# A change to a kernel

A Trainium2 kernel in raw Bass. Each change is traced through the code before it is run; then its result is given, and at the end why.

## The inputs

From the reference program:

~~~python
D_MODEL = 1024
BATCH = 1
SEQ = 256
DEPTH = 2
CHUNK = 64
D_PLE = 256
N_EVEN = (DEPTH + 1) // 2
N_ODD = DEPTH // 2
D_FF = 2816
A_HEADS = 8
A_KV_HEADS = 2
A_GROUP = A_HEADS // A_KV_HEADS
A_HEAD_DIM = 64
A_WIDTH = A_HEADS * A_HEAD_DIM
A_KV_WIDTH = A_KV_HEADS * A_HEAD_DIM
A_WINDOW = 128
A_PREV_CHUNKS = A_WINDOW // CHUNK
B_WIDTH = 512
B_BLOCKS = 8
B_BLOCK = B_WIDTH // B_BLOCKS
B_CONV = 4
RG_C = 8.0
AB_PROJ = A_WIDTH + 2 * A_KV_WIDTH + 2 * B_WIDTH
C_HEADS = 8
C_HEAD_DIM = 128
C_WIDTH = C_HEADS * C_HEAD_DIM
C_CONV = 4
C_PROJ = 4 * C_WIDTH + 2 * C_HEADS
DN_ALPHA = (2.0 * DEPTH) ** 0.25
DN_BETA = (8.0 * DEPTH) ** -0.25
LN_EPS = 1e-5
NORM_EPS = 1e-6
NEG = -1e30
GRID_W = 64
CTX_LEN = 256
HEAD_DIM = 64
A_GROUP_2 = A_HEADS // A_KV_HEADS
B_HEADS = 8
NA_ROWS = 8
NA_COLS = 16
Q_BLOCK = 128
ROPE_THETA = 10000.0
MLA_HEADS = 16
MLA_Q_LORA = 768
MLA_KV_LORA = 256
MLA_NOPE_DIM = 64
MLA_ROPE_DIM = 32
MLA_V_DIM = 64
CONV_WIDTH = 3
N_MOD = 6
EPS = 1e-6
def setup_inputs(seed=0):
    out = dict(first_inputs(seed))
    for name, value in second_inputs(seed + 1).items():
        if name != "x":
            out[name + "_2"] = value
    return out
def setup_inputs(seed=0):
    import zlib
    import numpy as np
    out = dict(_drawn_inputs(seed))
    spreads = {}
    factors = {'ple_bg': 8.0,
     'a_sinks': 8.0,
     'b_conv_b': 5.25,
     'b_ba': 8.0,
     'b_bx': 8.0,
     'c_norm_g': 8.0,
     'ctx_2': 5.83,
     'l0_q_gain_2': 8.0,
     'l0_k_gain_2': 8.0,
     'l0_rpb_2': 27.446,
     'l0_ln1_b_2': 2.795,
     'l0_conv_b_2': 8.0,
     'l0_ln2_b_2': 2.795,
     'l1_cq_gain_2': 8.0,
     'l1_ckv_gain_2': 8.0,
     'l1_w_uq_2': 5.629,
     'l1_ln1_b_2': 2.929,
     'l1_conv_b_2': 36.611,
     'l1_ln2_b_2': 2.867}
    for name, (base, spread) in spreads.items():
        noise = np.random.default_rng([zlib.crc32(name.encode()), seed]).standard_normal(out[name].shape)
        drawn = base * np.exp(spread * noise) if base else spread * noise
        out[name] = jnp.asarray(drawn.astype(out[name].dtype))
    for name, factor in factors.items():
        out[name] = (out[name] * factor).astype(out[name].dtype)
    return out
~~~

## The kernel

This version passes the check below. Parts that the changes do not touch are left out, as marked.

~~~python
from contextlib import ExitStack
import numpy as np
import concourse.bass as bass
from concourse import mybir
F32 = mybir.dt.float32
F32R = mybir.dt.float32r
ACT = mybir.ActivationFunctionType
ALU = mybir.AluOpType
AX = mybir.AxisListType
P = 128
D = 1024
KC = D // P
T = 256
F = 2816
NT = F // P
NPAIR = NT // 2
# ... lines 17 to 24 left out
STREAM = [
    ("ffn1_0", 3 * NPAIR), ("ab_in", 7), ("alibi", 2), ("ab_out", 4), ("ffn2_0", 3 * NPAIR),
    ("ple_p_0", 1), ("ple_g_0", 4),
    ("ffn1_1", 3 * NPAIR), ("c_g", 1), ("c_k", 4), ("c_v", 4), ("c_q", 4), ("c_z", 4), ("c_out", 4), ("ffn2_1", 3 * NPAIR),
    ("ple_p_1", 1), ("ple_g_1", 4),
    ("ada_0", 24), ("ada_1", 24), ("l0_in", 9), ("rpb", 2), ("l0_out", 4),
    ("l0_ffn", 2 * NPAIR + 12), ("l1_in", 5), ("l1_uq", 6), ("l1_ukv", 2), ("l1_out", 4), ("l1_ffn", 3 * NPAIR),
]
ROW = {}
_n = 0
for _name, _count in STREAM:
    ROW[_name] = _n
# ... lines 37 to 53 left out
CONSTS = [("ident", 128), ("mean", 128), ("ones", 128), ("mean64", 128), ("rot", 128),
          ("cosA", T), ("sinA", T), ("cosM", T), ("sinM", T),
          ("after", 128), ("upto", 128), ("upto64", 64), ("minus16", 64), ("in32", 64), ("in64", 64), ("ident64", 64),
          ("sum4", 32)]
CCOL = {}
_n = 0
for _name, _count in CONSTS:
    CCOL[_name] = _n
# ... lines 62 to 74 stand in the diff
       "l1_in": {0: 2, 1: 2, 2: 2, 3: 2, 4: 1}, "l1_uq": dict.fromkeys(range(6), 2), "l1_ukv": {0: 8, 1: 8},
       "l1_out": dict.fromkeys(range(4), 2)}
SPLIT = {"ab_in": [0, 1, 2, 3, 4, 5], "ab_out": [0, 1, 2, 3], "ple_g_0": [0, 1, 2, 3], "ple_g_1": [0, 1, 2, 3],
         **{name: [0, 1, 2, 3] for name in ("c_k", "c_v", "c_q", "c_z", "c_out")}}
LOADS = []
FREED = []
FIRST = {}
AT = {}
ADA_AT = []
ADA_BANK = ([0, 1, 2, 3, 5] + [6, 7, 3] + [6, 7, 6, 7, 6] + [6, 7, 3] + [6, 7, 6, 7, 6] + [6, 7, 3] + [3] * 16
            + [6, 7, 3] + [6, 7, 6, 7, 6])
TILES = []
TAKEN = []
TILE0 = {}
# ... lines 89 to 104 stand in the diff
            t0, load = len(TILES), n0
            for k in range(NPAIR):
                slots = [load, load + 1]
                LOADS.extend(ROW[name] + 2 * k + j for j in range(2))
                FREED.extend(("wl", t0 + 5 * k + 3 + j) for j in range(2))
                load += 2
                if k % 2 == 0:
                    LOADS.append(ROW[name] + 2 * NPAIR + k // 2)
                    FREED.append(("wl", t0 + 5 * min(k + 1, NPAIR - 1) + 5))
                    down = load
                    load += 1
                for half in range(2):
                    for j in range(2):
                        TILES.append((slots[j], False, half))
                        TAKEN.append(("gu", NT * ffn + 2 * k + half + 1))
                proj += 1
                TILES.append((down, True, k % 2))
                TAKEN.append(("pj", proj))
            for j in range(2):
                for k in range(NPAIR):
                    if k % 2 == 0:
                        LOADS.append(ROW[name] + 2 * NPAIR + 6 + k // 2)
                        FREED.append(("wl", t0 + (5 + j) * NPAIR + min(k + 1, NPAIR - 1) + 1))
                        down = load
                        load += 1
                    proj += 1
                    TILES.append((down, True, k % 2))
                    TAKEN.append(("pj", proj))
            assert load == len(LOADS) == n0 + count
# ... lines 134 to 147 stand in the diff
        if j0 == 0:
            FIRST[name] = n0
            TILE0[name], RAW0[name] = len(TILES), raw
        for j in range(j0, j0 + count):
            AT[name, j] = n0 + j - j0
            LOADS.append(ROW[name] + j)
            if j in SPLIT.get(name, ()):
                for half in range(2):
                    proj += 1
                    TILES.append((AT[name, j], name == "ab_out", half))
                    TAKEN.append(("pj", proj))
                FREED.append(("wl", len(TILES)))
            elif name in ("alibi", "rpb"):
                FREED.append(("scored", 2 * (j + 1) if name == "alibi" else 12 + 4 * (j + 1)))
            else:
# ... lines 163 to 170 stand in the diff
LNS = ["ffn1_0", "ab", "ffn2_0", "ffn1_1", "c", "ffn2_1", "l0_1x", "l0_1c", "l0_2x", "l0_2c", "l1_1", "l1_2"]
Z0 = {"ffn1_0": 0, "ab": 8, "ffn2_0": 16, "ffn1_1": 24, "c": 32, "ffn2_1": 40, "l0_1x": 48, "l0_1c": 56, "l0_2": 64,
      "l1_1": 80, "l1_2": 88}
# ... lines 174 to 179 left out
LN_COLS = ["l0_1", "l0_2", "l1_1"]
X_MADE = ["ffn1_0", "ffn2_0", "ffn1_1", "ffn2_1", "l1_2"]
LN_AB = {"ffn2_0": ("ab", 2), "ffn2_1": ("c", 10)}
X_AFTER = {"ffn1_0": "ab", "ab": "ffn2_0", "ffn2_0": "ple0", "ffn1_1": "c", "c": "ffn2_1", "ffn2_1": "ple1",
           "l0_1x": "l0_x", "l0_1c": "l0_c", "l1_1": "l1"}
FFN_LN = {"ffn1_0": "ffn1_0", "ffn2_0": "ffn2_0", "ffn1_1": "ffn1_1", "ffn2_1": "ffn2_1", "l1": "l1_2"}
ZIN = {k: i + 1 for i, k in enumerate(["ffn1_0", "ab", "ffn2_0", "ffn1_1", "c", "ffn2_1", "even", "l0_x", "l0_c",
                                       "odd", "l1"])}
XSPLITS = ["ffn1_0", "ab", "ab2", "ffn2_0", "ple0", "ffn1_1", "c", "c2", "ffn2_1", "ple1", "l0_x", "l0_c", "l1"]
ATT = [("ab", 8), ("e", 32), ("f", 16), ("m", 32)]
ATT0 = {"ab": 0, "e": 4, "f": 20, "m": 28}
# ... lines 191 to 201 left out
def build_program(nc, wstream, params, consts, xin, cin, pin, wab, out):
    with ExitStack() as top:
# ... lines 204 to 221 left out
        XH = put("XH", [8192])
        X, H = put("X", [2, KC, T], over=("XH", 0)), put("H", [2, KC, T], over=("XH", 16384))
        xc = put("xc", [2, KC, 2, T], F32R, ("XH", 0))
        xc_whole = put("xc_whole", [2, KC, 2, T], over=("XH", 0))
        Z = put("Z", [2, KC, T])
        big = put("big", [17408])
        wh = put("wh", [NB, KC, P], F32R, ("big", 0))
        wl = put("wl", [NB, KC, P], F32R, ("big", 24576))
# ... lines 230 to 288 left out
        signal = {"wl": low_part, "pj": proj_done, "gu": gate_up_done, "dn": down_done, "ada": ada_done,
                  "raw": raw_done, "scored": scored}
# ... lines 291 to 302 left out
        def tile_of(i):
            n, down, half = TILES[i]
            if down:
                return slot(n).rearrange("p (j c m) -> p j c m", j=2, m=P)[:, half, :, :]
# ... lines 307 to 310 left out
        def act_high(i):
            act.wait_ge(*loaded(TILES[i][0]))
            if PREV[i] is not None:
                name, value = TAKEN[PREV[i]]
                act.wait_ge(signal[name], value)
            act.activation(parts_of(i)[0], tile_of(i), ACT.Copy).then_inc(high_part, 1)
        def dve_low(i):
            hi, lo = parts_of(i)
            dve.wait_ge(high_part, i + 1)
            dve.tensor_tensor(lo, tile_of(i), hi.bitcast(F32), ALU.subtract).then_inc(low_part, 1)
        def act_xhigh(src):
            for c in range(0, KC, 2):
                act.activation(xs[:, c:c + 2, 0, :], src[:, c:c + 2, :], ACT.Copy).then_inc(x_high, 1)
# ... lines 324 to 359 left out
        ada = {"mm": 0, "copied": 0}
        def pe_ada(n):
            for _ in range(n):
# ... lines 363 to 367 left out
                if c == 0:
                    pe.wait_ge(*loaded(ADA_AT[a]))
# ... lines 370 to 415 left out
        def ln_half(name):
            return LN_HALF.get(name, 0)
        def ln_banks(name):
            return LN_BANKS.get(name, (4, 5))
# ... lines 420 to 464 left out
        def dve_pair(name, q, count=None):
            j = ln_half(name)
            dve.wait_ge(z_done, Z0[name] + 2 * q + 2 if count is None else count)
# ... lines 468 to 509 left out
        def dve_x(name):
            dve.wait_ge(z_gained, 8 * LNS.index(name) + 8)
            for c in range(KC):
                dve.tensor_scalar(X[:, 0, c, :], Z[:, 0, c, :], pcol(LN_GB[name][1], c), None, ALU.add).then_inc(x_done, 1)
# ... lines 514 to 525 left out
        def dve_layer_norm(name, ahead=()):
            for t in ahead[0:1]:
# ... lines 528 to 532 left out
            for t in ahead[1:2]:
# ... lines 534 to 539 left out
            if name in X_AFTER:
                dve_modulated_low(name, 1)
            dve_scaled(name, 3)
# ... lines 543 to 564 stand in the diff
            dve_gained(name, 1)
            dve_gained(name, 2)
            dve_low_of_gained(name, 1)
# ... lines 568 to 575 stand in the diff
            dve_scaled(name, 1)
            dve_scaled(name, 2)
            dve_modulated_low(name, 1)
            dve_scaled(name, 3)
            dve_modulated_low(name, 2)
            dve_modulated_low(name, 3)
# ... lines 582 to 597 left out
        def act_x_high(name, c):
# ... lines 599 to 601 left out
            else:
                g, b = ln_cols(name, c)
                act.wait_ge(z_normed, 4 * LN_LATE.index(name) + c // 2 + 1)
# ... lines 605 to 617 stand in the diff
            act_ada(ada_mms)
        def act_moments(name):
            for q in range(4):
# ... lines 621 to 625 left out
        def act_scale(name, halves=slice(0, 1)):
            if name in X_AFTER.values():
                act.wait_ge(x_high, x_parts(name) + 4)
            act.activation(Z[:, halves, :, :], X[:, halves, :, :], ACT.Copy, scale=ALPHA).then_inc(z_scaled, 1)
# ... lines 630 to 660 left out
        def pe_ffn(f, name):
            i0 = TILE0[name]
            def three(out, wi, x_hi, x_lo, c, start):
                w = BUF[wi]
                pe.matmul(out, wh[:, w, c, :], x_hi, start=start, stop=False, skip_group_check=True)
                pe.matmul(out, wl[:, w, c, :], x_hi, start=False, stop=False, skip_group_check=True)
# ... lines 667 to 694 left out
            pe.wait_ge(ada_copied, ada["mm"] // KC)
            down(0)
            for t in range(2, NT):
# ... lines 698 to 704 stand in the diff
            if src is not None:
                act_xhigh(src)
            def hidden(t):
                n, k, gate = NT * f + t, t % 4, ps[:, 4 + t % 4, 0:T]
                act.wait_ge(gate_up_done, n + 1)
                if conv is None:
                    act.activation(sg[:, k, :], gate, ACT.Silu).then_inc(silu_done, 1)
                else:
                    v = NT * (f - 4) + t
                    act.activation(cg[:, k, :], gate, ACT.Identity, scale=pcol(f"l{conv}_cw", NT + t),
                                   bias=pcol(f"l{conv}_cb", t)).then_inc(conv_mid, 1)
                    act.wait_ge(conv_side, 2 * v + 2)
                    act.activation(sg[:, k, :], cg[:, k, :], ACT.Silu).then_inc(silu_done, 1)
                act.wait_ge(hidden_done, n + 1)
                act.activation(hh[:, t % 2, :], hT[:, k, :], ACT.Copy).then_inc(hidden_high, 1)
            act_ada(copies)
            for i in range(ahead, 5):
                act_high(i0 + i)
            hidden(0)
            if name == "l1":
                act_residual("l1_1")
            else:
                if src is None:
                    act_residual_of_gained(name)
                else:
                    act_scale(name)
            act_high(i0 + 5)
            for t in range(1, NT):
# ... lines 733 to 742 stand in the diff
            def hidden(t):
                n, k = NT * f + t, t % 4
                gate, up = ps[:, 4 + k, 0:T], ps[:, 4 + k, T:2 * T]
                if conv is not None:
                    v = NT * (f - 4) + t
                    dve.wait_ge(conv_mid, v + 1)
                    dve.scalar_tensor_tensor(cg[:, k, 1:T], gate[:, 0:T - 1], pcol(f"l{conv}_cw", t), cg[:, k, 1:T],
                                             ALU.mult, ALU.add).then_inc(conv_side, 1)
                    dve.wait_ge(conv_side, 2 * v + 1)
                    dve.scalar_tensor_tensor(cg[:, k, 0:T - 1], gate[:, 1:T], pcol(f"l{conv}_cw", 2 * NT + t),
                                             cg[:, k, 0:T - 1], ALU.mult, ALU.add).then_inc(conv_side, 1)
                dve.wait_ge(silu_done, n + 1)
                dve.tensor_tensor(hT[:, k, :], sg[:, k, :], up, ALU.mult).then_inc(hidden_done, 1)
                dve.wait_ge(hidden_high, n + 1)
                dve.tensor_tensor(hl[:, t % 2, :], hT[:, k, :], hh[:, t % 2, :].bitcast(F32),
                                  ALU.subtract).then_inc(hidden_low, 1)
            for i in range(ahead, 5):
                dve_low(i0 + i)
            hidden(0)
            dve_low(i0 + 5)
            for t in range(1, NT):
# ... lines 764 to 769 stand in the diff
            dve.wait_ge(z_scaled, ZIN[name])
            for c in range(KC):
                if c % 2 == 0:
                    dve.wait_ge(*((down_bank, 3 * min(f, 4) + c // 2 + 1) if c < 6 else
                                  (down_done, NT * (min(f, 4) + 1))))
                y, z = ps[:, c // 2, (c % 2) * T:(c % 2 + 1) * T], Z[:, 0, c, :]
                dve.scalar_tensor_tensor(z, y, coef(c), z, ALU.mult, ALU.add).then_inc(z_done, 1)
                if c % 2 and name in FFN_LN:
                    dve_pair(FFN_LN[name], c // 2)
        def pe_raw_tiles(section, first, n_tiles, kc, rhs, N, bank, per_slot=2, M=P):
            for t in range(n_tiles):
                n = AT[section, first + t // per_slot]
# ... lines 782 to 796 left out
        def dve_softplus(use, src, sign, dst, tmp, tmp2):
            vdone(dve.tensor_scalar(dst, src, sign, None, ALU.mult))
# ... lines 799 to 845 left out
        def dve_attention(A, beside=()):
            n, G, base = A["n"], A["G"], ATT0[A["name"]]
            K = 1024 // G
            for i in range(n + 3):
                if i < n:
# ... lines 851 to 853 left out
                    top_ = dve.tensor_reduce(nm, ps[:, b0:b0 + 2, :].rearrange("p b (h k) -> p (b h) k", k=K), AX.X,
# ... lines 855 to 910 left out
        ab_y = put("ab_y", [8, T], over=("X", 8192))
# ... lines 912 to 920 left out
        lru_v = Steps(sem("lru_vector"), ["nsink", "c4", "conv", "cubic", "gelu", "la", "neg", "ix", "u", "y"])
        lru_a = Steps(sem("lru_scalar"), ["square", "tanh"] + [("gate", k) for k in range(8)] + ["a", "tanh_la", "root"])
        lru_p = sem("lru_gate_matmul")
        def ab_scores(i, banks):
            qt, hp = i // 2, i % 2
            n = FIRST["alibi"] + qt
# ... lines 927 to 941 left out
        att_ab = dict(name="ab", n=4, G=4, scores=ab_scores, pb=ab_pb, pt=ab_pt,
# ... lines 943 to 945 left out
        def pe_mixer_ab():
            t0 = TILE0["ab_in"]
            def bank(u):
                if 4 <= u < 12:
                    pe.wait_ge(ab_out_v, u - 3)
                elif u >= 12:
                    pe.wait_ge(ab_out_a, u - 11)
                return u % 4
            pe_two_tiles(t0, 0, 1, x_parts("ab"))
            pe_tile(t0 + 2, 2)
            pe.wait_ge(ada_copied, ada["mm"] // KC)
            pe_ada(8)
            for t in range(3, 12):
# ... lines 959 to 961 left out
                if t == 10:
                    pe.wait_ge(in_wab, 16)
                    pe.wait_ge(ada_copied, ada["mm"] // KC)
                    pe.wait_ge(*lru_v.at("conv"))
# ... lines 966 to 968 left out
            pe.wait_ge(*x_normed("ffn1_0"))
            pe_raw_tiles("ab_in", 6, 1, KC, lambda c: X[:, 0, c, :], T, lambda t: bank(12))
            w = slot(AT["ab_in", 6]).rearrange("p (c m) -> p c m", c=KC)
            pe_tokens(w[:, :, P:2 * P], KC, lambda c, tt: X[:, 0, c, tt * P:(tt + 1) * P], 2, P, lambda tt: bank(13 + tt))
# ... lines 973 to 976 left out
            for c in range(KC):
                i = TILE0["ab_out"] + c
                pe.wait_ge(x_low, 4 * XSPLITS.index("ab2") + c // 2 + 1)
                pe.wait_ge(low_part, i + 1)
                for o in range(KC):
                    y, w = ps[:, o // 2, (o % 2) * T:(o % 2 + 1) * T], BUF[i]
                    pe.matmul(y, wh[:, w, o, :], xs[:, c, 0, :], start=(c == 0 and o % 2 == 0), stop=False,
                              skip_group_check=True)
                    pe.matmul(y, wl[:, w, o, :], xs[:, c, 0, :], start=False, stop=False, skip_group_check=True)
# ... lines 986 to 988 left out
        def act_mixer_ab():
            t0 = TILE0["ab_in"]
            act_high(t0 + 2)
            act.wait_ge(*x_normed("ffn1_0"))
            act.dma_start(ab_w[:, :, :], wab).then_inc(in_wab, 16)
            act_scale("ab")
# ... lines 995 to 1016 left out
            act.wait_ge(*raw_tile("ab_in", 0))
            act.activation(ab_k[:, :], row(0), ACT.Copy).then_inc(ab_out_a, 1)
            for tt in range(2):
                act.wait_ge(*raw_tile("ab_in", 1 + tt))
# ... lines 1021 to 1029 left out
            t1 = TILE0["ab_out"]
            act.wait_ge(o_copied, 4)
            for q in range(4):
# ... lines 1033 to 1037 left out
                act.activation(xs[:, c, 0, :], ab_y[:, c, :], ACT.Copy).then_inc(x_high, 1)
                if q < 2:
                    act_high(t1 + 2 * q)
# ... lines 1041 to 1046 stand in the diff
                dve.tensor_scalar(ab_nsink, pcol("sink", 0, 8), -1.0, None, ALU.mult).then_inc(*lru_v("nsink"))
                dve.tensor_scalar(ab_hba, pcol("b_ba", 0, 4), 0.5, None, ALU.mult)
                dve.tensor_scalar(ab_hbx, pcol("b_bx", 0, 4), 0.5, None, ALU.mult)
                dve_softplus(0, pcol("b_lam", 0, 4), -1.0, ab_sp, ab_e1, ab_e2)
                dve.tensor_scalar(ab_c4, ab_sp, -4.0, None, ALU.mult).then_inc(*lru_v("c4"))
            def convolve(t):
                xt = ab_xb[:, t, :]
                vdone(dve.tensor_scalar(xt, ab_bx[:, t, 0:T], pcol("b_cw", t), pcol("b_cb", t), ALU.mult, ALU.add))
                for tap in range(1, 4):
# ... lines 1056 to 1059 left out
                    elif t == 3:
                        s.then_inc(*lru_v("conv"))
# ... lines 1062 to 1065 left out
            for t in range(12):
                if t + 2 < 12:
                    dve_low(t0 + t + 2)
                if t == 0:
                    dve_x("ffn1_0")
# ... lines 1071 to 1110 left out
            t1, k = TILE0["ab_out"], 4 * XSPLITS.index("ab2")
            for q in range(4):
# ... lines 1113 to 1118 left out
                    dve_low(t1 + 2 * q + 1)
                if q == 2:
                    dve_low(t1 + 4)
# ... lines 1122 to 1127 stand in the diff
                zc = Z[:, 0, c, :]
                dve.tensor_tensor(zc, zc, ps[:, c // 2, (c % 2) * T:(c % 2 + 1) * T], ALU.add).then_inc(z_done, 1)
                if c % 2:
                    dve_pair("ab", c // 2)
        def dve_add_branch(section, name, t, coef, half=0):
            if t == 0:
                dve.wait_ge(z_scaled, ZIN[{"l0_1x": "even", "l0_1c": "even", "l1_1": "odd"}.get(name, name)])
            if section in SPLIT:
                dve.wait_ge(*tile_done(TILE0[section] + t))
            else:
                dve.wait_ge(*raw_tile(section, 8 * half + t))
            z = Z[:, half, t, :]
            dve.scalar_tensor_tensor(z, row(t % 4), coef, z, ALU.mult, ALU.add).then_inc(z_done, 1)
        ple_pp, ple_th = (put(n, [8, T], over=(b, 8192)) for n, b in (("ple_pp", "X"), ("ple_th", "Z")))
# ... lines 1142 to 1158 left out
        def pe_ple(i):
            t0 = TILE0[f"ple_g_{i}"]
# ... lines 1161 to 1169 left out
        def act_ple(i, after):
            t0 = TILE0[f"ple_g_{i}"]
# ... lines 1172 to 1184 left out
        def dve_ple(i):
            t0 = TILE0[f"ple_g_{i}"]
# ... lines 1187 to 1191 left out
            for t in range(8):
# ... lines 1193 to 1198 left out
                dve.scalar_tensor_tensor(X[:, 0, t, :], ple_th[:, t, :], 0.5, X[:, 0, t, :], ALU.mult,
                                         ALU.add).then_inc(x_ple, 1)
        c_q, c_k, c_v = (put(n, [8, T], over=(b, 8192)) for n, b in (("c_q", "X"), ("c_k", "Z"), ("c_v", "H")))
        KB, Kd = put("c_KB", [8, 2, P], over=("H", 0)), put("c_Kd", [8, 2, P], over=("X", 0))
        c_eg, eD = put("c_eg", [8, T], over=("free", 0)), put("c_eD", [2, 8, CH], over=("free", 8192))
        c_small = put("c_small", [216], over=("free", 12288))
        P0, PT0, c_z = (put(n, s, over=("big", o)) for n, s, o in
                        (("c_P0", [2, 8, CH], 16384), ("c_PT0", [2, 8, CH], 20480), ("c_z", [8, T], 16384)))
# ... lines 1207 to 1212 left out
        V, nWT, c_ksq, c_o = put("c_V", [8, 2, P], over=("H", 8192)), KB, H[:, 0], c_k
# ... lines 1214 to 1228 left out
        c_tile = lambda t: (c_k, c_v, c_q)[t // 8][:, t % 8, :]
# ... lines 1230 to 1236 left out
        both = lambda *names: [(n, g) for n in names for g in G2]
        c_inv_p = Steps(sem("c_inverse_tensor"), both("kk", "L", "P1", "PT1", "Y1", "P2", "PT2", "Y2", "P3", "Y3", "T", "M1",
                                                      "X1", "T2", "M2", "X2"))
        c_inv_v = Steps(sem("c_inverse_vector"), both("LT", "PT0", "P0", "Y0", "Y1", "Y2", "L32", "Y3", "Ya", "Yb"))
        c_inv_a = Steps(sem("c_inverse_scalar"), both("L", "P1", "PT1", "P2", "PT2", "P3", "T", "M1", "T2", "M2"))
# ... lines 1242 to 1257 left out
        def pe_mixer_c():
            t0 = TILE0["c_k"]
# ... lines 1260 to 1278 left out
            def flipped(name, src, waits, bank):
# ... lines 1280 to 1348 left out
            pe.wait_ge(*x_normed("ffn1_1"))
            pe.wait_ge(*loaded(FIRST["c_g"]))
# ... lines 1351 to 1356 left out
            pe.wait_ge(ada_copied, ada["mm"] // KC)
# ... lines 1358 to 1361 left out
            pe.matmul(ps[:, 5, 16:32], const("after"), g_g, start=True, stop=True).then_inc(*c_gate_p("cum"))
# ... lines 1363 to 1392 left out
            for g in G2:
                chunk_products(4 + 2 * g, g, c_k).then_inc(*c_inv_p(("kk", g)))
# ... lines 1395 to 1458 left out
            chunk_products(2, 0, c_q).then_inc(c_att_p, 1)
# ... lines 1460 to 1466 left out
            chunk_products(2, 1, c_q).then_inc(c_att_p, 1)
# ... lines 1468 to 1477 left out
            pe.wait_ge(ada_copied, ada["mm"] // KC)
# ... lines 1479 to 1487 left out
            for t in range(8):
                if t >= 4:
                    pe.wait_ge(z_done, Z0["c"] + t - 3)
                if t == 3:
                    pe.wait_ge(ada_copied, ada["mm"] // KC)
                pe_tile(TILE0["c_out"] + t, t % 4, k if t == 0 else None)
        def act_mixer_c():
# ... lines 1495 to 1501 left out
            def square_k(k):
                act.wait_ge(c_silu, 2 * k + 2)
                act.activation(flat(c_ksq, k), flat(c_k, k), ACT.Square).then_inc(c_squared, 1)
# ... lines 1505 to 1530 left out
            act.wait_ge(*x_normed("ffn1_1"))
# ... lines 1532 to 1648 left out
            def z_tile(t):
                act.wait_ge(*tile_done(t0 + 24 + t))
                act.activation(c_z[:, t, :], row(t % 2), ACT.Silu if t < 6 else ACT.Copy).then_inc(c_z_a, 1)
# ... lines 1652 to 1671 left out
            for k in range(4):
                act.activation(flat(c_q, k), flat(c_q, k), ACT.Square, scale=(P * 1e-6) ** 0.5).then_inc(c_qsq, 1)
# ... lines 1674 to 1692 left out
            for k in range(4):
                if k == 1:
                    act.activation(c_z[:, 6:8, :], c_z[:, 6:8, :], ACT.Silu).then_inc(*c_o_a("z67"))
                act.wait_ge(*c_o_v.at(f"z{k}"))
# ... lines 1697 to 1702 stand in the diff
                x, y = row(t % 2), c_tile(t)
                dve.wait_ge(c_tap, t + 1)
                for back in range(1, 4):
# ... lines 1706 to 1756 left out
            def decayed_q(k):
                dve.wait_ge(c_silu, 24)
                dve.tensor_tensor(flat(c_eg, k), flat(c_eg, k), flat(c_q, k), ALU.mult).then_inc(c_qg, 1)
# ... lines 1760 to 1762 left out
            def gated_o(k):
                pair = flat(c_o, k)
                dve.scalar_tensor_tensor(pair, pair, pcol("c_ng"), flat(c_z, k), ALU.mult,
# ... lines 1766 to 1772 left out
            dve_x("ffn1_1")
# ... lines 1774 to 1777 left out
            dve.wait_ge(*raw_tile("c_g", 0))
# ... lines 1779 to 1930 left out
            for t in range(8):
                dve_add_branch("c_out", "c", t, 1.0)
                if t % 2:
# ... lines 1934 to 1939 stand in the diff
        e_xh, e_xl = put("e_xh", [2, KC, T], F32R, ("big", 32768)), put("e_xl", [2, KC, T], F32R, ("H", 0))
        e_yh, e_yl = put("e_yh", [2, 8, T], F32R, ("big", 0)), put("e_yl", [2, 8, T], F32R, ("big", 32768))
# ... lines 1942 to 1959 left out
        def act_slot_high(s):
# ... lines 1961 to 1965 left out
            elif s >= 2:
                before, k = E_SLOTS[s - 2]
                act.wait_ge(raw_done, FREED[FIRST[before] + k][1])
# ... lines 1969 to 1977 left out
        def pe_slot_tile(s, half, b, hi, lo, ready=None, before=0, N=2 * T):
            w_hi, w_lo = slot_parts(s)
            m = slice(half * P, (half + 1) * P)
# ... lines 1981 to 2229 left out
        def pe_both_ffn():
# ... lines 2231 to 2254 left out
            def last_down(j, k):
                i = B0 + NPAIR * j + k
                pe.wait_ge(low_part, i + 1)
                pe.wait_ge(f_low, NPAIR * j + k + 1)
# ... lines 2259 to 2380 left out
        def dve_both_ffn():
# ... lines 2382 to 2456 left out
            for m in range(1, 2 * NPAIR):
# ... lines 2458 to 2466 left out
                if k == 0:
# ... lines 2468 to 2471 left out
                    dve.wait_ge(*tile_done(B0 + NPAIR - 1))
# ... lines 2473 to 2489 left out
            dve.wait_ge(*tile_done(B0 + 2 * NPAIR - 1))
# ... lines 2491 to 2519 left out
        def pe_odd_mixer():
            pe.wait_ge(h_made, KC)
            half, both = lambda c: H[:, 0, c, :], lambda c: H[:, :, c, :]
# ... lines 2523 to 2534 left out
            pe_raw_tiles("l1_in", 0, 6, KC, half, T, bank_cq)
# ... lines 2536 to 2538 left out
            pe_raw_tiles("l1_in", 3, 2, KC, both, 2 * T, lambda t: 2 + t)
            pe_raw_tiles("l1_in", 4, 1, KC, both, 2 * T, lambda t: 0, per_slot=1, M=ROPE)
# ... lines 2541 to 2584 left out
            def bank_out(t):
                if t >= 4:
                    pe.wait_ge(z_done, Z0["l1_1"] + t - 3)
# ... lines 2588 to 2629 left out
        def dve_odd_mixer():
# ... lines 2631 to 2666 left out
            s.then_inc(*m_v_("q_rope"))
            for t in range(8):
                dve.wait_ge(*raw_tile("l1_ukv", t))
# ... lines 2670 to 2675 stand in the diff
        def tiles(section):
            return TILE0[section], TILE0[section] + 1
        def pe_program():
# ... lines 2679 to 2683 left out
            for i in range(2):
# ... lines 2685 to 2687 left out
                pe_layer_norm(("ab", "c")[i], fill)
# ... lines 2689 to 2695 left out
            pe_layer_norm("l1_1")
            pe_ffn(5, "l1")
            pe_layer_norm("l1_2")
        def act_program():
            for s, dst, src in ((in_params, PV[:, :], params), (in_x, X[:, 0, :, :], xin), (in_consts, CN[:, :], consts),
                                (in_p, PT_[:, :, :, :], pin)):
                act.dma_start(dst, src).then_inc(s, 16)
            act.wait_ge(in_params, 16)
            act.activation(cond[:, :, :, :], pcol("cond", 0, 16).rearrange("p (c j) -> p c j", j=2).unsqueeze(2)
# ... lines 2705 to 2725 stand in the diff
            act.dma_start(X[:, 1, :, :], cin).then_inc(in_ctx, 16)
            act_even_mixer()
# ... lines 2728 to 2734 stand in the diff
            act_factor("l1_2")
            for c in range(0, KC, 2):
                act.wait_ge(z_normed, 4 * LN_LATE.index("l1_2") + c // 2 + 1)
                act.activation(X[:, 0, c, :], Z[:, 0, c, :], ACT.Identity, scale=pcol("l1_ln2g", c),
                               bias=pcol("l1_ln2b", c)).then_inc(x_done, 1)
        def dve_program():
# ... lines 2741 to 2744 left out
                dve.tensor_scalar(ln_eps[:, at:at + KC], pcol(LN_GB[name][1], 0, KC), ALPHA, None, ALU.mult
                                  ).then_inc(eps_set, 1)
# ... lines 2747 to 2771 stand in the diff
            for q in range(4):
                dve_scaled("l1_2", q)
            for c in range(1, KC, 2):
                dve.wait_ge(z_normed, 4 * LN_LATE.index("l1_2") + c // 2 + 1)
                dve.tensor_scalar(X[:, 0, c, :], Z[:, 0, c, :], pcol("l1_ln2g", c), pcol("l1_ln2b", c), ALU.mult,
# ... lines 2777 to 2779 left out
        def sp_program():
            for n, r in enumerate(LOADS):
                if n >= RING:
                    name, value = FREED[n - RING]
                    sp.wait_ge(signal[name], value)
                src = wstream[bass.ds(r, 1), :, :].rearrange("a p n -> p (a n)")
                sp.dma_start(slot(n), src).then_inc(slot_loaded[n % RING], 16)
            sp.wait_ge(*x_normed("l1_2"))
            sp.dma_start(out, X[:, 0, :, :]).then_inc(out_done, 16)
# ... lines 2789 to 2801 left out
def _ffn_slots(dst, wg, wu, wd):
    for p in range(NPAIR):
# ... lines 2804 to 2807 left out
def _both_ffn_slots(dst, wg, wu, wd):
    for p in range(NPAIR):
# ... lines 2810 to 2812 left out
    for g in range(2):
        for t in range(NT):
            dst[2 * NPAIR + 6 * g + t // 4][:, (t % 4) * 512:(t % 4 + 1) * 512] = (
# ... lines 2816 to 2832 left out
def _rope_tables(dim, copies):
# ... lines 2834 to 2838 left out
    ang = np.tile(np.repeat(ang, 2, axis=1).T, (copies, 1))
    return np.cos(ang), np.sin(ang)
def _consts():
# ... lines 2842 to 2858 left out
    put("after", same(CH) & (a > b))
# ... lines 2860 to 2868 left out
def _layout(x):
    w = np.zeros((N_ROWS, P, SLOT), np.float32)
    def rows(name):
        return w[ROW[name]:ROW[name] + dict(STREAM)[name]]
# ... lines 2873 to 2880 left out
    _slots(rows("ab_in"), x["ab_w_in"][0][:, np.concatenate([768 + np.arange(1024), _pair_heads(256)])], 2 * P)
    rows("alibi")[:] = _alibi()
    ab_out = x["ab_w_out"][0][_pair_heads(512)]
    for j in range(4):
        rows("ab_out")[j] = _features(ab_out[j * 2 * P:(j + 1) * 2 * P]).reshape(P, -1)
    c_in = x["c_w_in"][0]
    _slots(rows("c_g"), c_in[:, 4 * D:], 16)
    for name, at in (("c_q", 0), ("c_k", D), ("c_v", 2 * D), ("c_z", 3 * D)):
        _slots(rows(name), c_in[:, at:at + D], 2 * P)
    _slots(rows("c_out"), x["c_w_out"][0], 2 * P)
# ... lines 2891 to 2927 left out
    both = np.stack([x["c_2"][0], x["c_ctx_2"]], axis=-1)
# ... lines 2929 to 2951 left out
~~~

## The check

Each version is built for the chip and then run in the instruction-level simulator with its race detector on. The run must end, and the outputs must be finite and agree with the reference within bounds. A version can fail by a data race, a semaphore race, a deadlock, NaN or inf, wrong values, a read of memory that it has not written, or a refusal by the build. The simulator fills memory that was never written with NaN and refuses most reads of bytes that still belong to an earlier tile. The race detector takes semaphore waits and drains, with what follows from them, as order. Queue order serves between TensorE's matmuls and transposes, except in the row-tile case below; on another engine it does not order a compute instruction's write after an earlier compute instruction's read, whatever the distance. It also counts as data races, when nothing orders them, two engines on one PSUM bank and 32-partition quadrant, reads included; two matmuls from different row tiles of one tiling mode into one bank and quadrant; and two Pool instructions in which different Q7 cores both read or both write the same 16 partitions, the cores being counted from each operand's start partition. A wait on an engine's compute instruction covers its earlier compute instructions. Most reads of SBUF or PSUM bytes last written under another tensor's name are refused, padding included.

## Change 1, to the kernel above

~~~diff
--- before.py
+++ after.py
@@ -62,13 +62,14 @@
     _n += _count
 N_CCOL = _n
 RING = 5
-SECTIONS = ([("ada", 5), ("ffn1_0", 33), ("ada", 3)] + [("ab_in", 1), ("ada", 1)] * 5
-            + [("ab_in", 2), ("alibi", 2), ("ab_out", 4), ("ada", 3), ("ffn2_0", 33), ("ple_p_0", 1)]
-            + [("ple_g_0", 1), ("ada", 1)] * 4 + [("ada", 1), ("ffn1_1", 33), ("ada", 3), ("c_g", 1)]
-            + [x for name in ("c_k", "c_v", "c_q", "c_z") for x in [(name, 1), ("ada", 1)] * 4]
-            + [("c_out", 4), ("ada", 3), ("ffn2_1", 33), ("ple_p_1", 1)] + [("ple_g_1", 1), ("ada", 1)] * 4
+SECTIONS = ([("ada", 5), ("ffn1_0", 33), ("ada", 1), ("ab_in", 1), ("ada", 3)] + [("ab_in", 1), ("ada", 1)] * 4
+            + [("ab_in", 2), ("alibi", 2), ("ab_out", 4), ("ada", 1), ("ffn2_0", 33), ("ple_p_0", 1)]
+            + [("ple_g_0", 1), ("ada", 1)] * 4 + [("ada", 1), ("ffn1_1", 33), ("ada", 1), ("c_k", 1), ("ada", 2), ("c_g", 1), ("ada", 1)]
+            + [x for name, n in (("c_k", 3), ("c_v", 4), ("c_q", 4), ("c_z", 4)) for x in [(name, 1), ("ada", 1)] * n]
+            + [("c_out", 4), ("ada", 1), ("ffn2_1", 33), ("ple_p_1", 1)] + [("ple_g_1", 1), ("ada", 1)] * 4
             + [("ada", 1), ("l0_in", 9), ("rpb", 2), ("l0_out", 4), ("l0_ffn", 40),
                ("l1_in", 5), ("l1_uq", 6), ("l1_ukv", 2), ("l1_out", 4), ("l1_ffn", 33)])
+ADA_IN = {"ffn2_0": 2, "ffn2_1": 2}
 FFNS = ["ffn1_0", "ffn2_0", "ffn1_1", "ffn2_1", "l0", "l1"]
 RAW = {"ab_in": {6: 3}, "ple_p_0": {0: 8}, "c_g": {0: 1}, "ple_p_1": {0: 8},
        "l0_in": {0: 2, 1: 2, 2: 2, 3: 2, 4: 2, 5: 2, 6: 2, 7: 4, 8: 0}, "l0_out": {0: 10, 1: 2, 2: 2, 3: 2},
@@ -89,16 +90,17 @@
 RAW0 = {}
 BUF = []
 PREV = []
+def _ada_slots(count):
+    for j in range(count):
+        LOADS.append(ROW["ada_0"] + len(ADA_AT))
+        ADA_AT.append(len(LOADS) - 1)
+        FREED.append(("ada", len(ADA_AT)))
 def _plan():
-    ada = raw = ffn = proj = 0
+    raw = ffn = proj = 0
     for name, count in SECTIONS:
         n0 = len(LOADS)
         if name == "ada":
-            for j in range(count):
-                ADA_AT.append(len(LOADS))
-                LOADS.append(ROW["ada_0"] + ada)
-                ada += 1
-                FREED.append(("ada", ada))
+            _ada_slots(count)
             continue
         if name == "l0_ffn":
             FIRST["l0"], TILE0["l0"] = n0, len(TILES)
@@ -134,14 +136,18 @@
             ffn += 1
             continue
         if count == 3 * NPAIR:
-            LOADS.extend(ROW[name] + j for j in range(count))
-            key = FFNS[ffn]
+            key, at = FFNS[ffn], []
             FIRST[key], TILE0[key] = n0, len(TILES)
+            for j in range(count):
+                if j == 2:
+                    _ada_slots(ADA_IN.get(key, 0))
+                at.append(len(LOADS))
+                LOADS.append(ROW[name] + j)
+                FREED.append(("wl", TILE0[key] + 3 * (2 * (j // 3) + 1) + j % 3 + 1))
             for t in range(NT):
                 for k in range(3):
-                    TILES.append((n0 + 3 * (t // 2) + k, k == 2, t % 2))
+                    TILES.append((at[3 * (t // 2) + k], k == 2, t % 2))
                     TAKEN.append(("dn", NT * min(ffn, 4) + t + 1) if k == 2 else ("gu", NT * ffn + t + 1))
-            FREED.extend(("wl", TILE0[key] + 3 * (2 * (j // 3) + 1) + j % 3 + 1) for j in range(count))
             ffn += 1
             continue
         j0 = sum(1 for section, _ in AT if section == name)
@@ -163,8 +169,15 @@
                 raw += RAW[name][j]
                 FREED.append(("raw", raw))
     first, last, both = TILE0["c_k"], TILE0["c_out"] + 8, TILE0["l0"]
+    turn = {"ffn1_1": 0, "ffn2_1": 4, "ple_g_1": 4}
     for i in range(len(TILES)):
-        BUF.append((i - first) % 4 if first <= i < last else (i - both) % 4 if both <= i < both + 7 * NPAIR else i % NB)
+        name = max((k for k in TILE0 if TILE0[k] <= i), key=TILE0.get)
+        if first <= i < last:
+            BUF.append((i - first) % 4)
+        elif both <= i < both + 7 * NPAIR:
+            BUF.append((i - both) % 4)
+        else:
+            BUF.append((i - TILE0[name] + turn[name]) % NB if name in turn else i % NB)
         PREV.append(max((j for j in range(i) if BUF[j] == BUF[i]), default=None))
 NB = 6
 _plan()
@@ -543,22 +556,18 @@
             if name in X_AFTER:
                 dve_modulated_low(name, 2)
                 dve_modulated_low(name, 3)
-        def dve_moments(name, ahead=()):
+        def dve_moments(name):
             i = MOMENTS.index(name)
-            for t in ahead[0:1]:
-                dve_low(t)
             dve_square_pair(name, 2)
             dve_square_pair(name, 3)
-            for t in ahead[1:2]:
-                dve_low(t)
             dve.wait_ge(square_of_mean, i + 1)
             dve_less_mean(name, 0)
             dve.wait_ge(var_done, LNS.index(name) + 1)
             dve.tensor_tensor(lnv[:, 0:T], row(5), rstd[:, 0:T], ALU.subtract).then_inc(var_ready, 1)
             dve_less_mean(name, 1)
             dve_less_mean(name, 2)
-        def dve_norm_to_parts(name, ahead=()):
-            dve_moments(name, ahead)
+        def dve_norm_to_parts(name):
+            dve_moments(name)
             dve_gained(name, 0)
             dve_less_mean(name, 3)
             dve_low_of_gained(name, 0)
@@ -568,8 +577,8 @@
             dve_gained(name, 3)
             dve_low_of_gained(name, 2)
             dve_low_of_gained(name, 3)
-        def dve_norm_to_modulated(name, ahead=()):
-            dve_moments(name, ahead)
+        def dve_norm_to_modulated(name):
+            dve_moments(name)
             dve_scaled(name, 0)
             dve_less_mean(name, 3)
             dve_modulated_low(name, 0)
@@ -605,13 +614,9 @@
                 h = act.activation(x_target(name, 0, c), Z[:, ln_half(name), c, :], ACT.Identity, scale=g, bias=b)
             if c % 2:
                 h.then_inc(x_high, 1)
-        def act_layer_norm(name, ada_mms=0, ahead=()):
+        def act_layer_norm(name, ada_mms=0):
             act.preload_act_table_set("natural_log_exp_and_others")
-            for t in ahead[0:1]:
-                act_high(t)
             act_moments(name)
-            for t in ahead[1:2]:
-                act_high(t)
             act_factor(name)
             for c in range(KC):
                 act_x_high(name, c)
@@ -698,7 +703,7 @@
                 gate_up(t)
                 down(t - 1)
             down(NT - 1)
-        def act_ffn(f, name, src, conv=None, ahead=0, copies=0):
+        def act_ffn(f, name, src, conv=None, ahead=0, copies=0, after=()):
             i0 = TILE0[name]
             if f:
                 act.wait_ge(gate_up_done, NT * f)
@@ -733,10 +738,13 @@
                 if t + 1 < NT:
                     act_high(i0 + 3 * t + 3)
                     act_high(i0 + 3 * t + 4)
+                else:
+                    for i in after:
+                        act_high(i)
                 hidden(t)
                 if t + 1 < NT:
                     act_high(i0 + 3 * t + 5)
-        def dve_ffn(f, name, src, coef, conv=None, ahead=0):
+        def dve_ffn(f, name, src, coef, conv=None, ahead=0, after=()):
             i0 = TILE0[name]
             if src is not None:
                 dve_xlow(name, src)
@@ -764,6 +772,9 @@
                 if t + 1 < NT:
                     dve_low(i0 + 3 * t + 3)
                     dve_low(i0 + 3 * t + 4)
+                else:
+                    for i in after:
+                        dve_low(i)
                 hidden(t)
                 if t + 1 < NT:
                     dve_low(i0 + 3 * t + 5)
@@ -1041,6 +1052,8 @@
                     act_high(t1 + 2 * q + 1)
             for t in (6, 7):
                 act_high(t1 + t)
+            for i in tiles("ffn2_0"):
+                act_high(i)
         def dve_mixer_ab():
             t0 = TILE0["ab_in"]
             def gate_columns():
@@ -1122,6 +1135,8 @@
                     dve_low(t1 + 5)
             for t in (6, 7):
                 dve_low(t1 + t)
+            for i in tiles("ffn2_0"):
+                dve_low(i)
             dve.wait_ge(*tile_done(t1 + 7))
             dve.wait_ge(z_scaled, ZIN["ab"])
             for c in range(KC):
@@ -1697,6 +1712,8 @@
                 act.activation(xs[:, 2 * k:2 * k + 2, 0, :], c_o[:, 2 * k:2 * k + 2, :], ACT.Copy).then_inc(x_high, 1)
             for t in range(4, 8):
                 act_high(TILE0["c_out"] + t)
+            for i in tiles("ffn2_1"):
+                act_high(i)
         def dve_mixer_c():
             t0 = TILE0["c_k"]
             def convolve(t):
@@ -1934,6 +1951,8 @@
                     dve_pair("c", t // 2)
                 if t + 4 < 8:
                     dve_low(TILE0["c_out"] + t + 4)
+                elif t + 2 < 8:
+                    dve_low(tiles("ffn2_1")[t - 4])
         e_qA, e_qB, e_kB, e_vB = (put("e_" + n, s, over=("big", 8192 * i)) for i, (n, s) in enumerate(
             (("qA", [4, 2 * T]), ("qB", [4, 2 * T]), ("kB", [4, 2 * T]), ("vB", [4, 512]))))
         e_y = put("e_y", [2, 8, T], over=("big", 32768))
@@ -2670,6 +2689,8 @@
                 dve.tensor_copy(m_k[0:NOPE, 2 * t + 1, :], ps[64:128, t % 4, :]).then_inc(*m_v_(f"kn{t}"))
             dve_attention(att_m)
             for t in range(8):
+                if 2 <= t < 4:
+                    dve_low(tiles("l1")[t - 2])
                 dve_add_branch("l1_out", "l1_1", t, MOD[:, 1, 16 + t, 0:1])
                 if t % 2:
                     dve_pair("l1_1", t // 2)
@@ -2705,21 +2726,21 @@
                            .broadcast_to([P, KC, 16, 2]), ACT.Silu).then_inc(cond_ready, 1)
             act_ada(40)
             act.wait_ge(in_x, 16)
-            act_ffn(0, "ffn1_0", X[:, 0])
+            act_ffn(0, "ffn1_0", X[:, 0], after=tiles("ab_in"))
             act.wait_ge(eps_set, 3)
-            act_layer_norm("ffn1_0", 64, ahead=tiles("ab_in"))
+            act_layer_norm("ffn1_0", 64)
             act_mixer_ab()
-            act_layer_norm("ab", 128, ahead=tiles("ffn2_0"))
-            act_ffn(1, "ffn2_0", None, ahead=2)
-            act_layer_norm("ffn2_0", ahead=tiles("ple_g_0"))
+            act_layer_norm("ab", 128)
+            act_ffn(1, "ffn2_0", None, ahead=2, after=tiles("ple_g_0"))
+            act_layer_norm("ffn2_0")
             act_ple(0, "ffn2_0")
             act.wait_ge(x_ple, 8)
-            act_ffn(2, "ffn1_1", X[:, 0], copies=168)
-            act_layer_norm("ffn1_1", 192, ahead=tiles("c_k"))
+            act_ffn(2, "ffn1_1", X[:, 0], copies=168, after=tiles("c_k"))
+            act_layer_norm("ffn1_1", 192)
             act_mixer_c()
-            act_layer_norm("c", 344, ahead=tiles("ffn2_1"))
-            act_ffn(3, "ffn2_1", None, ahead=2)
-            act_layer_norm("ffn2_1", ahead=tiles("ple_g_1"))
+            act_layer_norm("c", 344)
+            act_ffn(3, "ffn2_1", None, ahead=2, after=tiles("ple_g_1"))
+            act_layer_norm("ffn2_1")
             act_ple(1, "ffn2_1")
             act_ada(384)
             act.wait_ge(ple_sum, 16)
@@ -2728,7 +2749,9 @@
             act_both_ffn()
             act_odd_mixer()
             act.wait_ge(valued, ATT0["m"] + 16)
-            act_layer_norm("l1_1", ahead=tiles("l1"))
+            for i in tiles("l1"):
+                act_high(i)
+            act_layer_norm("l1_1")
             act_ffn(5, "l1", None, conv=1, ahead=2)
             act.preload_act_table_set("natural_log_exp_and_others")
             act_moments("l1_2")
@@ -2747,25 +2770,25 @@
             for s in (in_x, in_consts):
                 dve.wait_ge(s, 16)
             half = lambda c: 0.5
-            dve_ffn(0, "ffn1_0", X[:, 0], half)
-            dve_norm_to_parts("ffn1_0", tiles("ab_in"))
+            dve_ffn(0, "ffn1_0", X[:, 0], half, after=tiles("ab_in"))
+            dve_norm_to_parts("ffn1_0")
             dve_mixer_ab()
-            dve_norm_to_parts("ab", tiles("ffn2_0"))
-            dve_ffn(1, "ffn2_0", None, half, ahead=2)
-            dve_norm_to_parts("ffn2_0", tiles("ple_g_0"))
+            dve_norm_to_parts("ab")
+            dve_ffn(1, "ffn2_0", None, half, ahead=2, after=tiles("ple_g_0"))
+            dve_norm_to_parts("ffn2_0")
             dve_ple(0)
-            dve_ffn(2, "ffn1_1", X[:, 0], half)
-            dve_norm_to_parts("ffn1_1", tiles("c_k"))
+            dve_ffn(2, "ffn1_1", X[:, 0], half, after=tiles("c_k"))
+            dve_norm_to_parts("ffn1_1")
             dve_mixer_c()
-            dve_norm_to_parts("c", tiles("ffn2_1"))
-            dve_ffn(3, "ffn2_1", None, half, ahead=2)
-            dve_norm_to_parts("ffn2_1", tiles("ple_g_1"))
+            dve_norm_to_parts("c")
+            dve_ffn(3, "ffn2_1", None, half, ahead=2, after=tiles("ple_g_1"))
+            dve_norm_to_parts("ffn2_1")
             dve_ple(1)
             dve_adaln()
             dve_even_mixer()
             dve_both_ffn()
             dve_odd_mixer()
-            dve_norm_to_modulated("l1_1", tiles("l1"))
+            dve_norm_to_modulated("l1_1")
             dve_ffn(5, "l1", None, lambda c: MOD[:, 1, 40 + c, 0:1], conv=1, ahead=2)
             dve_moments("l1_2")
             dve_less_mean("l1_2", 3)
~~~

### Trace

1. Hunks in order.
 - `SECTIONS`/`ADA_IN`: new load order for ada, `ab_in`, `c_k`, `c_g`; two ada slots inside `ffn2_0` and `ffn2_1`.
 - `_ada_slots`, and FFN planning with `at`: `LOADS`, `FREED`, `ADA_AT`.
 - `turn`/`BUF`: which of the 6 `wh`/`wl` buffers a tile uses; `PREV` follows from it.
 - Layer norms lose `ahead`, the early tile conversions.
 - `act_ffn`/`dve_ffn` gain `after`: two conversions before the last `hidden`.
 - ab and c mixers, and the odd mixer, convert the next FFN's first two tiles.
 - The programs pass `after=tiles(...)` for `ab_in`, `ple_g_0`, `c_k`, `ple_g_1`.

2. Ada count. Old: 5+3+5+3+4+1+3+16+3+4+1 = 48. New: 5+1+3+4+1+2+4+1+1+2+1+15+1+2+4+1 = 48. By the end of `c_z` both give 40, and before `ffn1_1` both give 21, matching `copies=168`. The rows stay in order.

3. Ring at `ab_in`. Loads 0-4 are ada, 5-37 `ffn1_0`, 38 ada6, 39 ab0, 40-42 ada7-9, 43 ab1. Load 39 waits for FREED[34], which is j=29: wl 3*19+2+1 = 60, met before the last trip. Load 43 waits for ada6, consumed in the norm. Load 47 (ab3) waits for ada9, which PE takes after `pe_tile(t0 + 2, 2)`. It closes.

4. Ring at `ffn2_0`. Loads 55-58 are `ab_out`, 59 ada14, 60 f0, 61 f1, 62-63 ada15-16, 64 f2. f0 waits for ab_out0 and f1 for ab_out1, both freed by low parts made earlier. f2 waits for ada14, which the ab norm consumes (`act_layer_norm("ab", 128)` is 16 slots), before f2 is needed. It closes.

5. Ring at c. After f32 at q: ada22, k0 q+2, ada23, ada24, c_g q+5, ada25, k1 q+7, ada26, k2 q+9, ada27 q+10. k0 waits for f29, k1 for k0, k2 for ada24, ada27 for c_g. No new dependence blocks these. At the end ada41 waits for ada40. The printed c_out loop of PE has no `pe_ada`, and its t=3 waits for `ada_copied`, so ada40 is consumed before ACT can get past `act_high` of c_out tile 7 (whose PREV is c_out 3). It closes.

6. Tile indices: `ffn1_0` 0-65, `ab_in` 66-77, `ab_out` 78-85, `ffn2_0` 86-151, `ple_g_0` 152-159, `ffn1_1` 160-225, `c_k`..`c_out` 226-265, `ffn2_1` 266-331, `ple_g_1` 332-339.

7. Does `after` at `ffn1_0` wait for a buffer still in use? Tiles 66, 67 have BUF 0, 1; PREV is 60, 61, the gate and up tiles of t=20, TAKEN gu 21. ACT needs those before its last trip's `hidden(21)`, and gate_up(20) does not depend on it. Closed. For `ple_g_0`, 152%6 = 2 and 153%6 = 3; PREV is 146, 147, again gate and up of t=20. Closed. For `c_k`, BUF 0, 1; `ffn1_1` has turn 0, so PREV is its tiles 60, 61. Closed.

8. `ffn2_1` early tiles: BUF (0+4)%6 = 4 and 5. `wh` 4 and 5 occupy big bytes 16384-24575, where `c_z` lies. ACT writes them after `act.wait_ge(*c_o_v.at(f"z{k}"))` for k=3, the wait before it reads the gated `c_o`; the gating read `c_z`. DVE's low parts come after c_out tile 4 is done. The PREV tiles lie in `ffn1_1`, long consumed. Closed as far as printed.

9. `ple_g_1` relies on `turn` 4. How does `name` come out at i=332? `max((k for k in TILE0 if TILE0[k] <= i), key=TILE0.get)`: the generic branch runs `TILE0[name], RAW0[name] = len(TILES), raw` for every section, raw ones included. `("ple_p_1", 1)` comes just before `ple_g_1` and adds no tiles, so both entries are 332. Python's `max` returns the first maximal key, and a dict iterates in insertion order: `ple_p_1`. It is not in `turn`, so BUF falls to `i % NB`.

10. So BUF[332] = 332%6 = 2 and BUF[333] = 3, not 4 and 5. In `ffn2_1`, tile 266+m has BUF (m+4)%6. m=64 gives 68%6 = 2; m=65 gives 69%6 = 3. PREV[332] = 330, the up tile of t=21, TAKEN ("gu", 22*3+22 = 88). PREV[333] = 331, the down tile of t=21, TAKEN ("dn", 22*3+22 = 88).

11. Last trip t=21 of `act_ffn(3, "ffn2_1", ..., after=tiles("ple_g_1"))`: the `else` runs `act_high(332)`, then `act_high(333)`, then `hidden(21)`. `act_high(332)` waits for `gate_up_done` 88, which PE reaches. `act_high(333)` waits for `down_done` 88, the last down product of this FFN; `dve_ffn` awaits the same `NT * (min(f, 4) + 1)` = 88.

12. Can PE finish that down product? Its moving operand for t=21 is `hh[:, 1, :]` and `hl`, made from `hT`, which needs `sg` from ACT's `hidden(21)` Silu (`silu_done` 88). ACT issues that only after `act_high(333)`. The Trainium skill's PSUM page says the ScalarE queue is strict FIFO, so nothing later passes the stalled wait. DVE meanwhile stands in `dve_low(333)`, waiting for `high_part` 334, before its own `hidden(21)`. PE's `down(NT - 1)` waits for hidden parts that never come. The cycle is ACT → PE → DVE → ACT. Inner lines of PE's down are left out, but a correct down(21) must consume that hidden tile.

13. Odd mixer: `l1` tiles at 417, 418 have BUF 3, 4. DVE's low at t=2, 3 needs f0 and f1; f1 waits for l1_out slot 0's raw tiles, which use free banks. No cycle. What lies in big under those buffers is in left-out lines.

14. Weighing. The ring order, ada counts and the other three `after` uses close. The tie at 332 defeats the `turn` entry for `ple_g_1`, and ACT then waits for a down product that needs ACT's own next instruction. This holds on every schedule and comes before any later doubt, so the forecast is a deadlock at the end of `ffn2_1`.

Verdict before the run: it deadlocks (chance of passing: 4 in 100).

### Result

The version deadlocked.

~~~text
DeadlockException: Deadlock detected!
simulate(): machine quiescent with 55 timeline(s) still parked — deadlock:
  core 0 I-10187: parked on SemWait { wait: SyncWait { sync_type: semaphore, id: 129, ant_name: Some("hidden_low_done"), wait_mode: sem_ge_imm, wait_value: Some(88), wait_reg: None }, receive_overhead_ns: 29 }
  core 0
~~~

## Trying a fix

Steps 9 to 12 found this fault. The first visible park, `hidden_low_done` at 88 = 22*4, fits `down(21)` of `ffn2_1`; the rest is cut. A repair must name tiles 332 to 339 `ple_g_1`; later keys winning ties does so for every section. No other `turn` name is tied.

~~~diff
--- before.py
+++ after.py
@@ -172,5 +172,5 @@
     turn = {"ffn1_1": 0, "ffn2_1": 4, "ple_g_1": 4}
     for i in range(len(TILES)):
-        name = max((k for k in TILE0 if TILE0[k] <= i), key=TILE0.get)
+        name = max((k for k in reversed(TILE0) if TILE0[k] <= i), key=TILE0.get)
         if first <= i < last:
             BUF.append((i - first) % 4)
~~~

Tiles 332 and 333 now take buffers 4 and 5. Their `PREV` tiles are 326 and 327, gate and up of t=20, so both early conversions wait only for `gate_up_done` 87, which does not need `hidden(21)`. Load counts and ring order stay the same. The remaining risk lies after this point: the even mixer's hand-over of `big`, and the odd mixer's early writes into buffers 3 and 4, whose guards are partly left out. Chance of passing: 77 in 100.

The patched version passed the check.

The run confirms that naming tiles 332 to 339 `ple_g_1` ends the deadlock, and that no later doubt held in the simulator; the patched version was not run on a chip. The patch cures the fault and gives up no part of the change. A `turn` entry for `ple_p_1` would also serve. "for every section" is false: `c_g` starts at 228, so tiles 228 to 233, which belong to `c_k`, are named `c_g`, harmlessly, in the `(i - first) % 4` range.

## Why change 1 failed

The rule is the code's own circular wait, closed by ScalarE's strict FIFO from the Trainium skill's PSUM page. A chip would hang too by that rule (not run).

Before the change these lines were safe on both counts. The `ple_g_1` tiles were converted in the norm after the FFN, and plain `i % NB` for both sections made gate and up tiles of t=20 the previous users of their buffers.

The trace in hindsight. The forecast was right, with the real cause. Step 9 decided it by finding the shared start. Steps 10 to 12 turned it into a wait ahead of the last `hidden`.

The result fits PE stopping one hidden tile short, though the message does not name the engine. The patched version, with only the lookup changed, passed. That settles, for the simulator, the left-out lines that step 5 (c mixer), step 8 (`c_z` under buffers 4 and 5) and step 13 (`big` under the `l1` tiles) rested on. Step 12 rested on PE's left-out `down` lines, which the parked wait supports.

To carry over. When work is hoisted ahead of a loop's last trip, compute which earlier tile each hoisted buffer waits for and check that its consumer does not need work that the waiting engine issues only after the hoisted wait. When buffers are chosen by a section lookup, check sections that add no entries and so share a start.
